# A change to a kernel

A Trainium2 kernel in Tile. Each change is traced through the code before it is run; then its result is given, and at the end why.

## The inputs

From the reference program:

~~~python
D_MODEL = 1024
BATCH = 1
SEQ = 256
DEPTH = 2
GRID_W = 64
CTX_LEN = 256
N_EVEN = (DEPTH + 1) // 2
N_ODD = DEPTH // 2
MOD_CHUNKS = 6
DN_HEADS = 4
DN_DK = 128
DN_DV = 128
DN_SHORT_CONV = 5
DN_CHUNK = 64
QK_W = DN_HEADS * DN_DK
V_W = DN_HEADS * DN_DV
QKV_W = 2 * QK_W + V_W
AB_W = 2 * 2 * DN_HEADS
Z_W = V_W
DN_W = V_W
FN_GROUPS = 4
FN_GROUP_W = 128
FN_W = FN_GROUPS * FN_GROUP_W
HYB_IN_W = QKV_W + AB_W + Z_W + FN_W
MIX_W = DN_W + FN_W
CONF_D = D_MODEL
CONF_K = 31
MOE_EXPERTS = 32
MOE_GROUPS = 8
EXPERTS_PER_GROUP = MOE_EXPERTS // MOE_GROUPS
MOE_GROUP_SCORE_K = 2
MOE_TOP_K = 2
MOE_FF = 512
NORM_EPS = 1e-6
POS_BASE = 10000.0
kernel_name = 'hybrid_deltanet_fnet_conformer_moe_dit'
_drawn_inputs = setup_inputs
def setup_inputs(seed: int = 0) -> dict:
    key = jax.random.key(seed)
    ks = jax.random.split(key, 28)
    f32 = jnp.float32
    d = D_MODEL
    def nrm(k, shape, scale):
        return jax.random.normal(k, shape, f32) * scale
    dt = jnp.exp(jax.random.uniform(ks[11], (N_EVEN, 2, DN_HEADS), f32, math.log(1e-3), math.log(1e-1)))
    return {
        'x': nrm(ks[0], (BATCH, SEQ, d), 1.0),
        'c': nrm(ks[1], (BATCH, d), 1.0),
        'ctx': nrm(ks[2], (BATCH, CTX_LEN, d), 1.0),
        'c_ctx': nrm(ks[3], (d,), 1.0),
        'ada_w': nrm(ks[4], (DEPTH, d, MOD_CHUNKS * d), 0.5 * d ** -0.5),
        'ada_b': nrm(ks[5], (DEPTH, MOD_CHUNKS * d), 0.02),
        'norm1_g': 1.0 + nrm(ks[6], (DEPTH, d), 0.05),
        'norm2_g': 1.0 + nrm(ks[7], (DEPTH, d), 0.05),
        'hyb_w_in': nrm(ks[8], (N_EVEN, d, HYB_IN_W), d ** -0.5),
        'dn_conv_w': nrm(ks[9], (N_EVEN, DN_SHORT_CONV, QKV_W), DN_SHORT_CONV ** -0.5),
        'dn_a_log': jnp.log(jax.random.uniform(ks[10], (N_EVEN, 2, DN_HEADS), f32, 1.0, 16.0)),
        'dn_dt_bias': dt + jnp.log(-jnp.expm1(-dt)),
        'dn_onorm_g': 1.0 + nrm(ks[12], (N_EVEN, DN_DV), 0.05),
        'hyb_w_out': nrm(ks[13], (N_EVEN, MIX_W, d), MIX_W ** -0.5),
        'conf_w1': nrm(ks[14], (N_ODD, d, 2 * CONF_D), d ** -0.5),
        'conf_b1': nrm(ks[15], (N_ODD, 2 * CONF_D), 0.02),
        'conf_dw_w': nrm(ks[16], (N_ODD, CONF_K, CONF_D), CONF_K ** -0.5),
        'conf_dw_b': nrm(ks[17], (N_ODD, CONF_D), 0.02),
        'conf_ln_g': 1.0 + nrm(ks[18], (N_ODD, CONF_D), 0.05),
        'conf_ln_b': nrm(ks[19], (N_ODD, CONF_D), 0.02),
        'conf_w2': nrm(ks[20], (N_ODD, CONF_D, d), CONF_D ** -0.5),
        'conf_b2': nrm(ks[21], (N_ODD, d), 0.02),
        'router_w': nrm(ks[22], (d, MOE_EXPERTS), d ** -0.5),
        'router_bias': nrm(ks[23], (MOE_EXPERTS,), 0.01),
        'moe_w_gate': nrm(ks[24], (DEPTH, MOE_EXPERTS, d, MOE_FF), d ** -0.5),
        'moe_w_up': nrm(ks[25], (DEPTH, MOE_EXPERTS, d, MOE_FF), d ** -0.5),
        'moe_w_down': nrm(ks[26], (DEPTH, MOE_EXPERTS, MOE_FF, d), MOE_FF ** -0.5),
        'final_g': 1.0 + nrm(ks[27], (d,), 0.05),
    }
def setup_inputs(seed=0):
    import zlib
    import numpy as np
    out = dict(_drawn_inputs(seed))
    spreads = {}
    factors = {'ctx': 2.998,
     'c_ctx': 4.466,
     'dn_onorm_g': 4.13,
     'conf_b1': 8.0,
     'conf_dw_b': 8.0,
     'conf_ln_g': 6.789,
     'conf_ln_b': 8.0,
     'conf_b2': 8.0}
    for name, (base, spread) in spreads.items():
        noise = np.random.default_rng([zlib.crc32(name.encode()), seed]).standard_normal(out[name].shape)
        drawn = base * np.exp(spread * noise) if base else spread * noise
        out[name] = jnp.asarray(drawn.astype(out[name].dtype))
    for name, factor in factors.items():
        out[name] = (out[name] * factor).astype(out[name].dtype)
    return out
~~~

## The kernel

This version passes the check below. Parts that the changes do not touch are left out, as marked.

~~~python
import math
from contextlib import ExitStack
import numpy as np
import concourse.bass as bass
import concourse.tile as tile
from concourse import mybir
F32 = mybir.dt.float32
I32 = mybir.dt.int32
AF = mybir.ActivationFunctionType
# ... lines 10 to 16 stand in the diff
T = 256
NH = 4
EPS = 1e-6
QSCALE = 128.0 ** -0.5
# ... lines 21 to 24 left out
def _layout(table, items):
    off = 0
    for name, n in items:
        table[name] = (off, off + n)
        off += n
    return off
LEVELS = (8, 16)
N_CM = _layout(CONST_COLS, [
    ("ident", 128), ("ones", 128), ("tlt", 128), ("slot", 128), ("fold", 128), ("sel2", 8), ("selab", 32),
    ("rank_l", 16), ("iota8", 8), ("pr", 16), ("pc", 256),
# ... lines 35 to 41 stand in the diff
    ("ada_b", 96), ("n1", 16), ("n2", 16), ("cw", 60), ("b1", 16), ("dww", 248), ("dwb", 8),
    ("lng", 8), ("lnb", 8), ("b2", 8), ("fin", 8),
])
N_ROW = _layout(ROW_COLS, [("rb", 32), ("alog", 8), ("dtb", 8), ("on", 128)])
def _consts():
    cm = np.zeros((P, N_CM), np.float32)
    cx = np.zeros((P, N_CX), np.float32)
    def put(name, a):
        c, tab = (cm, CONST_COLS) if name in CONST_COLS else (cx, MIX_COLS)
        lo, hi = tab[name]
        c[:, lo:hi] = np.asarray(a, np.float32).reshape(P, hi - lo)
    i = np.arange(P)
    r, q = i[:, None], i[None, :]
    same = (r // 64) == (q // 64)
    lt, gt, le, ge = (same & (r < q)), (same & (r > q)), (same & (r <= q)), (same & (r >= q))
    def two(f, b):
        return np.stack([f, b], 1)
# ... lines 59 to 63 left out
    put("ident", np.eye(P))
    put("lhs_d", two(gt, lt))
    put("rg_m", two(chunk(le), chunk(ge)))
    put("cum", two(le, ge))
    put("half", two(np.broadcast_to(r < 64, (P, P)), np.broadcast_to(r >= 64, (P, P))))
    put("strict", two(chunk(lt), chunk(gt)))
    put("incl", two(chunk(le), chunk(ge)) * QSCALE)
    a, b = (i % 32)[:, None], np.arange(32)[None, :]
    lev = []
    for s in LEVELS:
# ... lines 74 to 80 stand in the diff
    put("bd4", ((i % 32)[:, None] // 8) == np.arange(4)[None])
    put("tlt", r < q)
    put("ones", np.ones((P, P)))
    s2 = np.zeros((P, 8))
# ... lines 85 to 90 left out
    put("sel2", s2)
    put("selab", sab)
    t = np.arange(T)
    ang = 2 * np.pi * ((t[:, None] * t[None, :]) % T) / T
    put("cs", (np.cos(ang) / 16.0).reshape(2, P, T).transpose(1, 0, 2))
    put("ss", (np.sin(ang) / 16.0).reshape(2, P, T).transpose(1, 0, 2))
    angw = 2 * np.pi * ((i[:, None] * i[None, :]) % P) / P
    put("cw", np.cos(angw) / math.sqrt(128.0))
    put("sw", -np.sin(angw) / math.sqrt(128.0))
    put("slot", np.broadcast_to(i[None], (P, 128)))
    put("fold", (r == q % 64))
    ii, jj = np.arange(4)[:, None], np.arange(4)[None, :]
    put("rank_l", np.broadcast_to((jj < ii).reshape(1, 16), (P, 16)))
    put("iota8", np.broadcast_to(np.arange(8)[None] + 100.0, (P, 8)))
    quarter = D // 4
    omega = (1.0 / np.power(np.float32(10000.0), np.arange(quarter, dtype=np.float32) / np.float32(quarter))).astype(np.float32)
    def axis(n):
        an = np.arange(n, dtype=np.float32)[:, None] * omega[None, :]
        return np.concatenate([np.sin(an), np.cos(an)], -1)
    put("pr", axis(T // 64).T.reshape(4, P, 4).transpose(1, 0, 2))
    put("pc", axis(64).T.reshape(4, P, 64).transpose(1, 0, 2))
    return cm, cx
class Ring:
    def __init__(self, nc, plan):
        self.nc = nc
        self.plan = plan
        self.at = {}
        self.issued = 0
        self.queue = {}
        self.free = []
    def add(self, tiles):
        self.free = list(tiles) + self.free
        self.pump()
    def pump(self):
        while self.issued < len(self.plan):
            kind, src = self.plan[self.issued]
            if kind is None:
                self.nc.sync.dma_start(*src)
                self.issued += 1
                continue
            if not self.free:
                return
            t = self.free.pop(0)
            shp = list(src.shape)
            v = t if len(shp) == 2 else t.rearrange("p (a b) -> p a b", a=shp[1])
            self.nc.sync.dma_start(v, src)
            self.at[self.issued] = t
            self.queue.setdefault(kind, []).append(self.issued)
            self.issued += 1
    def can(self, kind, n):
        return len(self.queue.get(kind, ())) >= n
    def take(self, n, kind="w"):
        q = self.queue[kind]
        ids, self.queue[kind] = q[:n], q[n:]
        assert len(ids) == n
        return ids, [self.at[j] for j in ids]
    def done(self, ids):
        for i in ids:
            self.free.append(self.at.pop(i))
        self.pump()
    def state(self):
        return dict(self.at), self.issued, {k: list(v) for k, v in self.queue.items()}, list(self.free)
    def restore(self, st):
        self.at, self.issued, self.queue, self.free = dict(st[0]), st[1], {k: list(v) for k, v in st[2].items()}, list(st[3])
class Streams:
# ... lines 156 to 158 left out
    def add(self, gen, prio, ready=None):
        self.s.append([self.t if ready is None else ready, prio, len(self.s), gen])
    def run(self):
        while self.s:
            can = [x for x in self.s if x[0] <= self.t]
# ... lines 164 to 174 left out
def build(nc, tc, A, ctx, dbg=None):
    dbg = dbg or {}
    ve, se, ge, te = nc.vector, nc.scalar, nc.gpsimd, nc.tensor
    cst = ctx.enter_context(tc.tile_pool(name="cst", bufs=1))
    cm = cst.tile([P, N_CM], F32, name="cm")
    col = cst.tile([P, N_COL], F32, name="col")
    row = cst.tile([P, N_ROW], F32, name="row")
    xT = cst.tile([P, KT, T], F32, name="xT")
    cv = cst.tile([P, KT, 2], F32, name="cv")
    rw = cst.tile([P, KT, 32], F32, name="rw")
    mods = cst.tile([P, 2, 48], F32, name="mods")
    modc = cst.tile([P, 16], F32, name="modc")
    eps = cst.tile([P, 1], F32, name="eps")
    sil = cst.tile([P, KT, 62], F32, name="sil")
    cx = None
    def C(name, r=None, **kw):
        if name in CONST_COLS:
            lo, hi = CONST_COLS[name]
            v = cm[:, lo:hi]
        else:
            lo, hi = MIX_COLS[name]
            v = cx[:, lo:hi]
        return v.rearrange(r, **kw) if r else v
    def CC(name):
        lo, hi = COL_COLS[name]
        return col[:, lo:hi]
    def RR(name):
        lo, hi = ROW_COLS[name]
        return row[:, lo:hi]
    ident = C("ident")
    ones = C("ones")
    q = nc.sync
    q.dma_start(cv, A["cv"])
    q.dma_start(cm, A["cm"])
    q.dma_start(xT, A["xin"])
    q.dma_start(col, A["col"])
    ve.memset(eps, EPS)
    ge.memset(sil, 0.0)
    se.activation(sil[:, :, 30:32], cv, AF.Silu)
    def blk(ap, j):
        b = ap[:, 512 * j:512 * (j + 1)].rearrange("(k p) f -> p k f", p=P)
        return [b[:, 0:4], b[:, 4:8]]
    def rsqrt_bc(out, ps, scale):
        se.activation(out, ps, AF.Ln, bias=eps, scale=scale)
        se.activation(out, out, AF.Exp, scale=-0.5)
    def MOD(l, i):
        return mods[:, l, 8 * i:8 * i + 8]
    def wblk():
        ids, (a, b) = ring.take(2)
        va = a.rearrange("p (k f) -> p k f", k=4)
        vb = b.rearrange("p (k f) -> p k f", k=4)
        return ids, lambda k, lo, hi: (va if k < 4 else vb)[:, k % 4, lo:hi]
    def slots(name, n):
        pool = ctx.enter_context(tc.tile_pool(name=name, bufs=1, side=RIGHT, reuse_waits="tile"))
        return [pool.tile([P, 2048], F32, name=f"{name}_{i}") for i in range(n)]
    def expert_plan(l, e):
        out = []
        for w in (A["gate"], A["up"]):
            v = w[l, e].rearrange("(p k) f -> p (k f)", p=P)
            out += [v[:, 0:2048], v[:, 2048:4096]]
        for h in range(2):
            out.append(A["down"][l, e, 256 * h:256 * h + 256].rearrange("(k p) d -> p k d", p=P))
        return out
    with ExitStack() as c0:
        ma = c0.enter_context(tc.tile_pool(name="ma", bufs=1))
        h2 = c0.enter_context(tc.tile_pool(name="h2", bufs=2))
        pps = c0.enter_context(tc.tile_pool(name="pps", bufs=1, space=PSUM))
        cx = ma.tile([P, N_CX], F32, name="cx")
        wab = ma.tile([P, KT, 32], F32, name="wab")
# ... lines 244 to 266 stand in the diff
            add("w", expert_plan(0, e))
        for j in range(2):
            add("w", blk(A["conf_w1"], j) + blk(A["conf_w1"], j + 2))
        for j in range(2):
            add("w", blk(A["conf_w2"], j))
        for e in range(32):
# ... lines 273 to 278 stand in the diff
        vtm = ma.tile([P, NH, 4, 128], F32, name="vtm")
        ftm = ma.tile([P, 2, 512], F32, name="ftm")
# ... lines 281 to 293 stand in the diff
        cds = ma.tile([P, 2, 4, 8], F32, name="cds")
        sc4 = ma.tile([P, 4, NH, 8], F32, name="sc4")
        bp, necg, btl, qecg = (sc4[:, i] for i in range(4))
        ready = set()
# ... lines 298 to 311 stand in the diff
            for i in range(4):
                te.matmul(pm[:, 8 * i:8 * i + 8], sb[:, 128 * i:128 * i + 128], C("sel2"), start=True, stop=True)
            bias = CC("ada_b")[:, 0:16].rearrange("p (b i) -> p b i", i=4)
            src = pm[:, 0:32].rearrange("p (i b m) -> p b i m", i=4, m=2)
            ve.tensor_tensor(mods[:, 0, 0:16].rearrange("p (b i) -> p b i", i=4), src[:, :, :, 0], bias, op=ALU.add)
            ve.tensor_tensor(modc[:, 0:16].rearrange("p (b i) -> p b i", i=4), src[:, :, :, 1], bias, op=ALU.add)
# ... lines 318 to 343 stand in the diff
        def bt4(m, n=4):
            return m.unsqueeze(2).to_broadcast([m.shape[0], 2, n, m.shape[-1]])
        def hps(name):
            return pps.tile([P, 512], F32, name=name, tag="hd", bufs=4)
        def head(hd):
            dh = [slice(4 * d + hd, 4 * d + hd + 1) for d in range(2)]
            gv = gt_.rearrange("p t (d h) -> p d t h", d=2)[:, :, :, hd]
            bv = bt_.rearrange("p t (d h) -> p d t h", d=2)[:, :, :, hd]
            rg = h2.tile([P, 2, 4, 64], F32, name="rg", tag="A")
# ... lines 353 to 365 stand in the diff
                te.matmul(pkv[:, tt], kT[:, hd, 128 * tt:128 * tt + 128], kT[:, hd, 128 * tt:128 * tt + 128], start=True, stop=True)
            yield 1.4, 0.2
            pd = hps("pd")
            pdv = pd.rearrange("p (d t c) -> p d t c", d=2, t=4)
            for d in range(2):
                te.matmul(pd[:, 256 * d:256 * d + 256], C("lhs_d")[:, 128 * d:128 * d + 128], rg[:, d], start=True, stop=True)
# ... lines 372 to 386 stand in the diff
            ve.tensor_tensor(cmp_, C("d8").unsqueeze(1).to_broadcast([P, 8, 8]), cmp_, op=ALU.subtract)
            R = h2.tile([P, 8, 8, 8], F32, name="R", tag="A")
            ge.tensor_tensor(R, cmp_.unsqueeze(2).to_broadcast([P, 8, 8, 8]),
                             C("d8").unsqueeze(1).unsqueeze(3).to_broadcast([P, 8, 8, 8]), op=ALU.mult)
            yield 0.9, 7.0
            pA = hps("pA")
            te.matmul(pA, C("blk8"), R.rearrange("p s j c -> p (s j c)"), start=True, stop=True)
            pAv = pA.rearrange("p (d t j c) -> p d t j c", d=2, t=4, j=8)
            U8 = h2.tile([P, 2, 4, 8], F32, name="U8", tag="H")
            ve.tensor_copy(U8.rearrange("p d t c -> p (d t) c"), C("d8").unsqueeze(1).to_broadcast([P, 8, 8]))
            sub = h2.tile([P, 2, 4, 8], F32, name="sub", tag="I")
            for i in range(1, 8):
                for d in range(2):
                    c = i if d == 0 else 7 - i
                    js = slice(0, c + 1) if d == 0 else slice(c, 8)
                    ve.tensor_tensor(sub[:, d, :, js], pAv[:, d, :, js, c], U8[:, d, :, js], op=ALU.mult)
# ... lines 403 to 466 stand in the diff
                yield 0.0, 0.5
            pq = hps("pq")
            pqv = pq[:, 0:256].rearrange("p (t c) -> p t c", t=2)
            for tt in range(2):
                te.matmul(pqv[:, tt], kT[:, hd, 256 + 128 * tt:384 + 128 * tt], qT[:, hd, 128 * tt:128 * tt + 128], start=True, stop=True)
            Pm = h2.tile([P, 2, 2, 64], F32, name="Pm", tag=f"N{hd}", bufs=1)
            for hf in range(2):
                rs = slice(64 * hf, 64 * hf + 64)
                ve.tensor_tensor(Pm[rs], pqv[rs, :, rs].unsqueeze(1).to_broadcast([64, 2, 2, 64]), dI[rs], op=ALU.mult)
            yield 0.5, 0.1
            St = None
            for st in range(8):
                info = []
                for d in range(2):
                    g = st if d == 0 else ((3 - st) if st < 4 else (11 - st))
                    info.append((d, g, g // 2, slice(64 * (g % 2), 64 * (g % 2) + 64)))
                isx = st >= 4
                r_ = h2.tile([P, 128], F32, name="r_", tag=f"r{hd}", bufs=1)
                if st == 0:
                    for d, g, tt, rs in info:
                        ge.tensor_copy(r_[rs], vtm[rs, hd, tt])
                else:
                    px = hps("px")
                    for d, g, tt, rs in info:
                        te.matmul(px[rs, 0:128], kT[:, hd, 64 * g:64 * g + 64], St[:, d], start=True, stop=True)
                    for d, g, tt, rs in info:
                        ve.scalar_tensor_tensor(r_[rs], px[rs, 0:128], necg[rs, hd, st:st + 1], vtm[rs, hd, tt], op0=ALU.mult, op1=ALU.add)
                yield 0.35, 0.75
                pw = hps("pw")
                for d, g, tt, rs in info:
                    te.matmul(pw[rs, 0:128], U[rs, 4 * d + tt, :], r_[rs], start=True, stop=True)
                vn = h2.tile([P, 128], F32, name="vn", tag=f"vn{hd}", bufs=1)
                vt2 = h2.tile([P, 128], F32, name="vt2", tag=f"vt{hd}", bufs=1)
                if st < 7:
                    ve.tensor_scalar(vt2, pw[:, 0:128], btl[:, hd, st:st + 1], None, op0=ALU.mult)
                if isx:
                    se.activation(vn, pw[:, 0:128], AF.Copy, scale=bp[:, hd, st:st + 1])
                yield 0.35, 0.5
                So = St
                if st < 7:
# ... lines 507 to 513 stand in the diff
                        for d, g, tt, rs in info:
                            ve.scalar_tensor_tensor(Sn[:, d], St[:, d], cds[:, g % 2, tt, dh[d]], pS[:, 128 * d:128 * d + 128], op0=ALU.mult, op1=ALU.add)
                    St = Sn
                if isx:
                    po = hps("po")
                    for d, g, tt, rs in info:
                        te.matmul(po[rs, 0:128], Pm[rs, d, tt - 2, :], vn[rs], start=True, stop=True)
                    for d, g, tt, rs in info:
                        te.matmul(po[rs, 128:256], qT[:, hd, 64 * g - 256:64 * g - 192], So[:, d], start=True, stop=True)
                    o2 = h2.tile([P, 128], F32, name="o2", tag=f"o{hd}", bufs=1)
                    se.copy(o2, po[:, 0:128])
                    for d, g, tt, rs in info:
                        dst = onum[rs, tt - 2, 128 * hd:128 * hd + 128]
                        if st >= 6:
                            ge.tensor_tensor(o2[rs], o2[rs], dst, op=ALU.add)
                        ve.scalar_tensor_tensor(dst, po[rs, 128:256], qecg[rs, hd, st:st + 1], o2[rs], op0=ALU.mult, op1=ALU.add)
                yield (1.2 if isx else 0.6), 0.75
            ready.add(("o", hd))
        def bulk():
            c9 = ExitStack()
            pj = c9.enter_context(tc.tile_pool(name="pj", bufs=2))
            cid, (xc,) = ring.take(1)
            xc = xc.rearrange("p (k t) -> p k t", k=KT)
            for k in range(KT):
                xk = xT[:, k, :].rearrange("p (r c) -> p r c", c=64)
                if k < 4:
                    pos = C("pr")[:, 4 * k:4 * k + 4].unsqueeze(2).to_broadcast([P, 4, 64])
                else:
                    pos = C("pc")[:, 64 * (k - 4):64 * (k - 3)].unsqueeze(1).to_broadcast([P, 4, 64])
# ... lines 543 to 551 left out
            rsqrt_bc(rstd, ps, 1.0 / D)
            h = pj.tile([P, KT, 512], F32, name="h", bufs=1)
            for k in range(KT):
                for s in range(2):
                    sl = slice(256 * s, 256 * s + 256)
# ... lines 557 to 579 left out
            def gates_a():
                pab2 = pps.tile([P, 512], F32, name="pab2", tag="ada")
                for tt in range(4):
                    te.matmul(pab2[:, 16 * tt:16 * tt + 16], abs_[:, 128 * tt:128 * tt + 128], C("selab")[:, 0:16], start=True, stop=True)
                ab = ma.tile([P, 4, 16], F32, name="ab")
                ve.tensor_copy(ab, pab2[:, 0:64].rearrange("p (a b) -> p a b", a=4))
                ea = ma.tile([P, 8], F32, name="ea")
                sp = ma.tile([P, 4, 8], F32, name="sp")
                sp2 = ma.tile([P, 4, 8], F32, name="sp2")
                se.activation(bt_, ab[:, :, 8:16], AF.Sigmoid)
                se.activation(ea, RR("alog"), AF.Exp)
                ve.tensor_tensor(sp, ab[:, :, 0:8], RR("dtb").unsqueeze(1).to_broadcast([P, 4, 8]), op=ALU.add)
# ... lines 592 to 597 left out
                ve.scalar_tensor_tensor(gt_, sp, -1.0, ea.unsqueeze(1).to_broadcast([P, 4, 8]), op0=ALU.mult, op1=ALU.mult)
            def gates_b():
                gps = pps.tile([P, 512], F32, name="gps", tag="ada")
                cum = C("cum", "p (d c) -> p d c", d=2)
                tail = C("lhs_d", "p (d c) -> p d c", d=2)
                half = C("half", "p (d c) -> p d c", d=2)
# ... lines 604 to 606 left out
                for hf in range(2):
                    te.matmul(gps[:, 64 + 32 * hf:96 + 32 * hf], half[:, hf], gt_, start=True, stop=True)
                ecum = ma.tile([P, 2, 4, 8], F32, name="ecum")
# ... lines 610 to 617 left out
                for hf in range(2):
                    rs = slice(64 * hf, 64 * hf + 64)
                    for i in range(4):
                        ve.tensor_copy(sc4[rs, i, :, hf::2].rearrange("p h s -> p s h"), quad[rs, i, :, 0:4])
                        for tp in range(2):
                            s0_ = 2 * (1 - tp) + (1 - hf)
                            ve.tensor_copy(sc4[rs, i, :, s0_:s0_ + 5:4].rearrange("p h s -> p s h"), quad[rs, i, tp::2, 4:8])
            def conv(dst, ps_, tile_i, nseg):
                w5 = CC("cw").rearrange("p (j m) -> p j m", j=5)[:, :, tile_i]
                d3 = dst.rearrange("p (s t) -> p s t", s=nseg)
                p3 = ps_.rearrange("p (s t) -> p s t", s=nseg)
                se.activation(d3, p3, AF.Copy, scale=w5[:, 2:3])
                for j in (0, 1, 3, 4):
                    o = j - 2
                    a, b = max(0, -o), 256 - max(0, o)
                    ve.scalar_tensor_tensor(d3[:, :, a:b], p3[:, :, a + o:b + o], w5[:, j:j + 1], d3[:, :, a:b], op0=ALU.mult, op1=ALU.add)
            def l2(dst, n):
                sq = pj.tile([P, 512], F32, name="sql", tag="sq")
                se.activation(sq[:, 0:n], dst, AF.Square)
                ps_ = pps.tile([P, 512], F32, name="l2ps", tag="ada")
                te.matmul(ps_[:, 0:n], ones, sq[:, 0:n], start=True, stop=True)
                rs_ = pj.tile([P, 512], F32, name="l2r", tag="rstd", bufs=1)
# ... lines 640 to 656 stand in the diff
                    gates_a()
# ... lines 658 to 667 stand in the diff
                    S.add(head(1), 1)
                vT = pj.tile([P, 512], F32, name="vT", tag="vT", bufs=1)
                conv(vT, pp, 8 + hd, 2)
                se.activation(vT, vT, AF.Silu)
                yield 8.0, 4.0
                pt = pps.tile([P, 512], F32, name="ptv", tag="bulk", bufs=3)
                for tt in range(4):
# ... lines 675 to 701 stand in the diff
            cs2, ss2 = C("cs", "p (t c) -> p t c", t=2), C("ss", "p (t c) -> p t c", t=2)
            for g in range(4):
                pf = pps.tile([P, 512], F32, name="pf", tag="bulk", bufs=3)
                for i, m in enumerate((cs2, ss2)):
# ... lines 706 to 708 left out
                se.copy(gf, pf)
                yield 1.8, 0.6
                pf2 = pps.tile([P, 512], F32, name="pf2", tag="bulk", bufs=3)
                te.matmul(pf2[:, 0:256], C("cw"), gf[:, 0:256], start=True, stop=False)
                te.matmul(pf2[:, 0:256], C("sw"), gf[:, 256:512], start=False, stop=True)
                se.copy(mix[:, 4 + g, :], pf2[:, 0:256])
# ... lines 715 to 722 stand in the diff
                first, last = kt == 4, kt == NH - 1
                for kk in range(KT):
                    w = ws[kk // 4].rearrange("p (k f) -> p k f", k=4)[:, kt % 4, 128 * (kk % 4):128 * (kk % 4) + 128]
                    te.matmul(po[kk // 2][:, 256 * (kk % 2):256 * (kk % 2) + 256], w, mix[:, kt, :],
                              start=first and kk % 2 == 0, stop=last, skip_group_check=True)
            while not ring.can("w", 2):
                yield 0.0, 1.0
            ids, ws = ring.take(2)
            for kt in range(4, 8):
                out_k(kt, ws)
                yield 3.5, 0.0
            ring.done(ids)
            while not ring.can("w", 2):
                yield 0.0, 1.0
            ids, ws = ring.take(2)
            ssq = ma.tile([P, NH, 2], F32, name="ssq_o")
            for hd in range(NH):
                while ("o", hd) not in ready:
                    yield 0.0, 0.5
                for tt in range(2):
                    osq = h2.tile([P, 128], F32, name="osq", tag=f"r{hd}", bufs=1)
                    se.activation(osq, onum[:, tt, 128 * hd:128 * hd + 128], AF.Square, accum_out=ssq[:, hd, tt:tt + 1])
# ... lines 745 to 748 left out
                yield 0.0, 2.5
                pt = hps("pto")
                for tt in range(2):
                    te.transpose(pt[:, 128 * tt:128 * tt + 128], onum[:, tt, 128 * hd:128 * hd + 128], ident)
                se.copy(mix[:, hd, :], pt[:, 0:256])
                yield 0.1, 0.5
                out_k(hd, ws)
                yield 3.5, 0.0
            ring.done(ids)
            for kk in range(KT):
                ve.scalar_tensor_tensor(xT[:, kk, :], po[kk // 2][:, 256 * (kk % 2):256 * (kk % 2) + 256], MOD(0, 2)[:, kk:kk + 1], xT[:, kk, :], op0=ALU.mult, op1=ALU.add)
            yield 0.0, 0.0
        S.add(bulk(), 9)
        S.run()
    if "x1" in dbg:
        q.dma_start(A["x1"], xT)
        return
    ring.add(slots("rb", NR2))
    def moe(l):
        with ExitStack() as c1:
            mp = c1.enter_context(tc.tile_pool(name=f"mp{l}", bufs=1))
            pg = c1.enter_context(tc.tile_pool(name=f"pg{l}", bufs=2, space=PSUM))
# ... lines 771 to 774 left out
            with ExitStack() as c2:
# ... lines 776 to 800 left out
                for tt in range(2):
                    for hk in range(2):
                        pt = pg.tile([P, 512], F32, name="ptt", tag="gu", bufs=4)
                        for k in range(4):
                            te.transpose(pt[:, 128 * k:128 * k + 128], tT[:, 4 * hk + k, 128 * tt:128 * tt + 128], ident)
                        dst = ttok[:, tt].rearrange("t (k p) -> t p k", k=8)[:, 64 * hk:64 * hk + 64, :]
# ... lines 807 to 912 left out
            def down(us, hid, y, n, first, last):
                pt = pg.tile([P, 512], F32, name="pth", tag="tr")
# ... lines 915 to 935 left out
            def group(g, n, more):
# ... lines 937 to 962 left out
                for j in range(4):
                    ids, us = ring.take(6)
# ... lines 965 to 983 left out
            for g in range(8):
                rv = nc.values_load(cnt[0:1, g:g + 1], min_val=0, max_val=256)
                st = ring.state()
# ... lines 987 to 999 left out
    with ExitStack() as c3:
        wk1 = c3.enter_context(tc.tile_pool(name="wk1", bufs=1))
        s1 = c3.enter_context(tc.tile_pool(name="s1", bufs=2))
        pc = c3.enter_context(tc.tile_pool(name="pc", bufs=4, space=PSUM))
# ... lines 1004 to 1019 left out
        b1 = CC("b1")
        for jb in range(2):
            vid, wv = wblk()
            gid, wg = wblk()
            for i in range(4):
                kt = 4 * jb + i
                pu = pc.tile([P, 512], F32, name="pu1", tag="pu")
# ... lines 1027 to 1055 left out
        for jb in range(2):
            ids, w = wblk()
            for i in range(4):
                kk = 4 * jb + i
                pu = pc.tile([P, 512], F32, name="pu1", tag="pu")
# ... lines 1061 to 1085 left out
def host_arrays(i):
# ... lines 1087 to 1104 left out
    row = np.zeros((P, N_ROW), f)
# ... lines 1106 to 1119 left out
def kernel(**inputs):
# ... lines 1121 to 1124 left out
    A = {n: nc.dram_tensor(n, a.shape, mybir.dt.from_np(a.dtype), kind="ExternalInput").ap() for n, a in arrays.items()}
    A["y"] = nc.dram_tensor("y", (P, KT, T), F32, kind="ExternalOutput").ap()
# ... lines 1127 to 1132 left out
~~~

## The check

Each version is built for the chip and then run in the instruction-level simulator with its race detector on. The run must end, and the outputs must be finite and agree with the reference within bounds. A version can fail by a data race, a semaphore race, a deadlock, NaN or inf, wrong values, a read of memory that it has not written, or a refusal by the build. The simulator fills memory that was never written with NaN and refuses most reads of bytes that still belong to an earlier tile. Tile gives a tile its slot at its first write; tiles of one tag take their slots in the order in which the code first writes them, while other ready work may be reordered; a deadlock over slots is found when the kernel is built.

## Change 1, to the kernel above

~~~diff
--- before.py
+++ after.py
@@ -10,7 +10,8 @@
 ALU = mybir.AluOpType
 PSUM = bass.MemoryType.PSUM
 RIGHT = "right"
-NR1, NRX, NR2 = 4, 3, 10
+ADA_LAT = 2.6
+NR1, NRX, NR2 = 3, 3, 10
 P = 128
 D = 1024
 KT = 8
@@ -35,7 +36,7 @@
 ])
 N_CX = _layout(MIX_COLS, [
     ("lhs_d", 256), ("rg_m", 128), ("cum", 256), ("half", 256), ("strict", 128), ("incl", 128),
-    ("lev", 64 * len(LEVELS)), ("bd8", 64), ("blk8", 128), ("d8", 8), ("bd4", 4),
+    ("lev", 256 * len(LEVELS)), ("diag", 128), ("off", 128), ("bd8", 64), ("blk8", 128), ("d8", 8), ("bd4", 4),
     ("cs", 512), ("ss", 512), ("cw", 128), ("sw", 128),
 ])
 N_COL = _layout(COL_COLS, [
@@ -74,7 +75,11 @@
         low = ((a // (2 * s)) == (b // (2 * s))) & ((a // s) % 2 == 1) & ((b // s) % 2 == 0)
         up = ((a // (2 * s)) == (b // (2 * s))) & ((a // s) % 2 == 0) & ((b // s) % 2 == 1)
         lev.append(two(low, up))
-    put("lev", np.stack(lev, 1))
+    blk = i // 32
+    own = (blk[:, None, None] == np.arange(4)[None, :, None])
+    put("lev", np.stack([np.stack([(m[:, d][:, None, :] & own).reshape(P, P) for d in range(2)], 1) for m in lev], 1))
+    put("diag", blk[:, None] == blk[None, :])
+    put("off", (blk[:, None] ^ 1) == blk[None, :])
     put("bd8", ((i % 64)[:, None] // 8) == (np.arange(64)[None] // 8))
     put("blk8", (r // 8) == (q // 8))
     put("d8", (i % 8)[:, None] == np.arange(8)[None])
@@ -244,23 +249,19 @@
         ge.memset(wab, 0.0)
         wi = A["hyb_w_in"]
         sbc = ma.tile([P, D], F32, name="sbc")
-        def adat(l, jp):
-            r0 = (0 if l == 0 else 4096) + 256 * jp
-            return A["ada_t"][r0:r0 + 256].rearrange("(j p) c -> p j c", p=P)
         plan = []
         def add(kind, units):
             plan.extend((kind, u) for u in units)
+        def blk2(ap, j):
+            return [ap[:, 512 * j + 256 * u:512 * j + 256 * u + 256].rearrange("(k p) f -> p k f", p=P) for u in range(2)]
         add("w", [A["ctxin"]])
         for j in range(4):
             add("w", blk(A["ada_a"], j))
-        add(None, [(cx, A["cx"]), (row, A["row"]), (rw, A["rw"]), (sbc, A["cbc"]),
-                   (wab[:, :, 0:16], wi[:, 1536:1552].rearrange("(k p) f -> p k f", p=P))])
-        n_ada = [(0, j) for j in range(16)] + [(1, j) for j in range(24)]
-        def add_a(n):
-            add("a", [adat(*n_ada.pop(0)) for _ in range(n)])
-        for src, n in ((blk(wi, 1), 1), (blk(wi, 2), 2), (blk(wi, 0), 5), (blk(wi[:, 2064:], 0), 6), (blk(wi[:, 1552:], 0), 26)):
+        add(None, [(sbc, A["cbc"]), (row, A["row"]), (wab[:, :, 0:16], wi[:, 1536:1552].rearrange("(k p) f -> p k f", p=P))])
+        add("w", blk2(wi, 1))
+        add(None, [(cx, A["cx"]), (rw, A["rw"])])
+        for src in (blk2(wi, 2), blk2(wi, 0), blk2(wi[:, 2064:], 0), blk2(wi[:, 1552:], 0)):
             add("w", src)
-            add_a(n)
         wo = [blk(A["hyb_w_out"], j) for j in range(2)]
         add("w", [wo[0][1], wo[1][1], wo[0][0], wo[1][0]])
         for e in range(32):
@@ -273,6 +274,8 @@
             add("w", expert_plan(1, e))
         ring = Ring(nc, plan)
         ring.add(slots("ra", NR1))
+        (at,) = slots("rc", 1)
+        aring = Ring(nc, [("a", A["ada_t"][128 * j:128 * j + 128]) for j in range(80)])
         S = Streams()
         kT = ma.tile([P, NH, 512], F32, name="kT")
         qT = ma.tile([P, NH, 256], F32, name="qT")
@@ -281,13 +284,8 @@
         ztm = ma.tile([P, 2, 512], F32, name="ztm")
         onum = ma.tile([P, 2, 512], F32, name="onum")
         mix = ma.tile([P, KT, 256], F32, name="mix")
-        kzb = [ma.tile([P, 2, 4, 128], F32, name=f"kz{i}") for i in range(NH)]
-        for i in range(NH):
-            ge.memset(kzb[i][64:128, 0], 0.0)
-            ge.memset(kzb[i][0:64, 1], 0.0)
+        ktm = ma.tile([P, NH, 4, 128], F32, name="ktm")
         Ub = [ma.tile([P, 8, 64], F32, name=f"Ub{i}") for i in range(NH)]
-        for i in range(NH):
-            ge.memset(Ub[i], 0.0)
         gt_ = ma.tile([P, 4, 8], F32, name="gt_")
         bt_ = ma.tile([P, 4, 8], F32, name="bt_")
         quad = ma.tile([P, 4, 4, 8], F32, name="quad")
@@ -298,14 +296,14 @@
         def ada_first(pool):
             pa = pps.tile([P, 512], F32, name="pa", tag="ada")
             for bi in range(4):
-                ids, w = wblk()
                 for r in range(2):
+                    ids, (w,) = ring.take(1)
+                    w = w.rearrange("p (k f) -> p k f", k=4)
                     for g in range(4):
-                        k = 2 * g + r
-                        te.matmul(pa[32 * g:32 * g + 32, :], sil[:, k, 30 - 2 * bi:62 - 2 * bi], w(k, 0, 512),
+                        te.matmul(pa[32 * g:32 * g + 32, :], sil[:, 4 * r + g, 30 - 2 * bi:62 - 2 * bi], w[:, g],
                                   start=(bi == 0 and r == 0), stop=(bi == 3 and r == 1))
-                ring.done(ids)
-                yield 2.0, 0.0
+                    ring.done(ids)
+                    yield 1.0, 1.9
             sb = pool.tile([P, 512], F32, name="adasb", tag="rstd", bufs=1)
             se.copy(sb, pa)
             pm = pps.tile([P, 512], F32, name="pm", tag="ada")
@@ -318,26 +316,22 @@
             yield 1.2, 0.5
         def ada_rest():
             se.activation(sbc, sbc, AF.Silu)
-            for n in range(40):
-                while not ring.can("a", 1):
-                    yield 0.0, 1.0
-                l, jp = (0, n) if n < 16 else (1, n - 16)
-                ids, (w,) = ring.take(1, "a")
-                for i in range(2):
-                    j = (16 if l == 0 else 0) + 2 * jp + i
-                    if n % 3 == 2:
-                        pr = w[:, D * i:D * i + D]
-                        ge.tensor_tensor(pr, w[:, D * i:D * i + D], sbc, op=ALU.mult)
-                        se.activation(pr, pr, AF.Copy, accum_out=mods[:, l, j:j + 1])
-                    else:
-                        jk = w[:, D * i:D * i + D]
-                        ve.scalar_tensor_tensor(jk, w[:, D * i:D * i + D], 1.0, sbc, op0=ALU.mult, op1=ALU.mult, accum_out=mods[:, l, j:j + 1])
-                ring.done(ids)
-                yield 0.0, 4.0
-            ve.tensor_tensor(mods[:, 0, 16:48], mods[:, 0, 16:48], CC("ada_b")[:, 16:48], op=ALU.add)
+            aring.add([at[:, 0:1024], at[:, 1024:2048]])
+            for n in range(80):
+                l, j = (0, 16 + n) if n < 32 else (1, n - 32)
+                ids, (w,) = aring.take(1, "a")
+                if n % 3 == 2:
+                    ge.tensor_tensor(w, w, sbc, op=ALU.mult)
+                    se.activation(w, w, AF.Copy, accum_out=mods[:, l, j:j + 1])
+                else:
+                    ve.scalar_tensor_tensor(w, w, 1.0, sbc, op0=ALU.mult, op1=ALU.mult, accum_out=mods[:, l, j:j + 1])
+                aring.done(ids)
+                if n == 7:
+                    ve.tensor_tensor(mods[:, 0, 16:24], mods[:, 0, 16:24], CC("ada_b")[:, 16:24], op=ALU.add)
+                yield 0.0, ADA_LAT
+            ve.tensor_tensor(mods[:, 0, 24:48], mods[:, 0, 24:48], CC("ada_b")[:, 24:48], op=ALU.add)
             ve.tensor_tensor(mods[:, 1], mods[:, 1], CC("ada_b")[:, 48:96], op=ALU.add)
-            ready.add("mods")
-        lev = C("lev", "p (l d c) -> p l d c", l=len(LEVELS), d=2)
+        lev = C("lev", "p (l d b c) -> p l d b c", l=len(LEVELS), d=2, b=4)
         rgm = C("rg_m", "p (d c) -> p d c", d=2)
         stm = C("strict", "p (d c) -> p d c", d=2)
         icm = C("incl", "p (d c) -> p d c", d=2)
@@ -353,13 +347,11 @@
             ge.tensor_tensor(rg, gv.unsqueeze(3).to_broadcast([P, 2, 4, 64]), bt4(rgm), op=ALU.mult)
             mb = h2.tile([P, 2, 4, 64], F32, name="mb", tag="B")
             ge.tensor_tensor(mb, bv.unsqueeze(3).to_broadcast([P, 2, 4, 64]), bt4(stm), op=ALU.mult)
-            kz = kzb[hd]
+            kz = ktm[:, hd]
             pt = hps("ptk")
             for tt in range(4):
                 te.transpose(pt[:, 128 * tt:128 * tt + 128], kT[:, hd, 128 * tt:128 * tt + 128], ident)
-            for hf in range(2):
-                rs = slice(64 * hf, 64 * hf + 64)
-                se.copy(kz[rs, hf], pt[rs, :].rearrange("p (a b) -> p a b", a=4))
+            se.copy(kz, pt.rearrange("p (a b) -> p a b", a=4))
             pk = hps("pk")
             pkv = pk.rearrange("p (t c) -> p t c", t=4)
             for tt in range(4):
@@ -372,15 +364,14 @@
             dec = h2.tile([P, 2, 4, 64], F32, name="dec", tag="C")
             se.activation(dec, pdv, AF.Exp)
             dI = h2.tile([P, 2, 2, 64], F32, name="dI", tag=f"D{hd}", bufs=1)
-            dS = h2.tile([P, 2, 4, 64], F32, name="dS", tag="E")
-            ge.tensor_tensor(dS, dec, mb, op=ALU.mult)
+            AT = mb
+            ge.tensor_tensor(AT, dec, mb, op=ALU.mult)
             ge.tensor_tensor(dI, dec[:, :, 2:4], bt4(icm, 2), op=ALU.mult)
-            AT = h2.tile([P, 2, 4, 64], F32, name="AT", tag="F")
             for hf in range(2):
                 rs = slice(64 * hf, 64 * hf + 64)
-                ve.tensor_tensor(AT[rs], pkv[rs, :, rs].unsqueeze(1).to_broadcast([64, 2, 4, 64]), dS[rs], op=ALU.mult)
+                ve.tensor_tensor(AT[rs], pkv[rs, :, rs].unsqueeze(1).to_broadcast([64, 2, 4, 64]), AT[rs], op=ALU.mult)
             A8 = AT.rearrange("p d t c -> p (d t) c")
-            tmp = h2.tile([P, 8, 64], F32, name="tmp", tag="B")
+            tmp = h2.tile([P, 8, 64], F32, name="tmp", tag="C")
             ge.tensor_tensor(tmp, A8, C("bd8").unsqueeze(1).to_broadcast([P, 8, 64]), op=ALU.mult)
             cmp_ = h2.tile([P, 8, 8], F32, name="cmp_", tag="G")
             ve.tensor_reduce(cmp_, tmp.rearrange("p s (b c) -> p s c b", b=8), axis=mybir.AxisListType.X, op=ALU.add)
@@ -403,64 +394,54 @@
                     ve.tensor_reduce(U8[:, d, :, c], sub[:, d, :, js], axis=mybir.AxisListType.X, op=ALU.add)
             Uc = h2.tile([P, 8, 32], F32, name="Uc", tag="J")
             Tc = h2.tile([P, 8, 32], F32, name="Tc", tag="K")
-            Vc = h2.tile([P, 8, 32], F32, name="Vc", tag="L")
+            Ad = h2.tile([P, 8, 2, 64], F32, name="Ad", tag="X", bufs=1)
+            Ao = h2.tile([P, 8, 2, 64], F32, name="Ao", tag="Y", bufs=1)
+            for dst, m in ((Ad, "diag"), (Ao, "off")):
+                ge.tensor_tensor(dst, A8.unsqueeze(2).to_broadcast([P, 8, 2, 64]),
+                                 C(m, "p (h c) -> p h c", h=2).unsqueeze(1).to_broadcast([P, 8, 2, 64]), op=ALU.mult)
+            Vx = h2.tile([P, 8, 4, 32], F32, name="Vx", tag="Z", bufs=1)
             ve.tensor_tensor(Uc.rearrange("p s (b c) -> p s b c", b=4),
                              U8.rearrange("p d t c -> p (d t) c").unsqueeze(2).to_broadcast([P, 8, 4, 8]),
                              C("bd4").unsqueeze(1).unsqueeze(3).to_broadcast([P, 8, 4, 8]), op=ALU.mult)
             ve.transpose(Tc.rearrange("p s c -> p (s c)"), Uc.rearrange("p s c -> p (s c)"))
             yield 0.9, 4.5
+            def wide(name):
+                return hps(name)[:, 0:256].rearrange("p (s c) -> p s c", s=8)
             for li in range(len(LEVELS)):
-                pv = hps("pv")
-                pvv = pv[:, 0:256].rearrange("p (s c) -> p s c", s=8)
+                pv = wide("pv")
                 for st in range(8):
-                    for b in range(4):
-                        rs = slice(32 * b, 32 * b + 32)
-                        cs_ = slice(32 * (b % 2), 32 * (b % 2) + 32)
-                        te.matmul(pvv[rs, st], A8[rs, st, cs_], Tc[rs, st, :], start=True, stop=True)
-                ve.tensor_tensor(Vc.rearrange("p (d t) c -> p d t c", d=2), pvv.rearrange("p (d t) c -> p d t c", d=2),
-                                 bt4(lev[:, li]), op=ALU.mult)
-                yield 2.3, 0.6
-                pu = hps("pu")
-                puv = pu[:, 0:256].rearrange("p (s c) -> p s c", s=8)
+                    te.matmul(pv[:, st], Ad[:, st], Tc[:, st], start=True, stop=True)
+                for d in range(2):
+                    ve.tensor_tensor(Vx[:, 4 * d:4 * d + 4], pv[:, 4 * d:4 * d + 4].unsqueeze(2).to_broadcast([P, 4, 4, 32]),
+                                     lev[:, li, d].unsqueeze(1).to_broadcast([P, 4, 4, 32]), op=ALU.mult)
+                yield 0.6, 1.3
+                pu = wide("pu")
                 for st in range(8):
-                    for b in range(4):
-                        rs = slice(32 * b, 32 * b + 32)
-                        te.matmul(puv[rs, st], Vc[rs, st, :], Uc[rs, st, :], start=True, stop=True)
-                ve.tensor_tensor(Uc, Uc, puv, op=ALU.subtract)
+                    te.matmul(pu[:, st], Vx[:, st], Uc[:, st], start=True, stop=True)
+                ve.tensor_tensor(Uc, Uc, pu, op=ALU.subtract)
                 ve.transpose(Tc.rearrange("p s c -> p (s c)"), Uc.rearrange("p s c -> p (s c)"))
-                yield 2.3, 0.9
-            def pair(s, hf):
-                b0, b1 = 2 * hf, 2 * hf + 1
-                return (b0, b1) if s < 4 else (b1, b0)
+                yield 0.6, 0.9
             U = Ub[hd]
             for b in range(4):
                 rs = slice(32 * b, 32 * b + 32)
                 ge.tensor_copy(U[rs, :, 32 * (b % 2):32 * (b % 2) + 32], Uc[rs])
-            pv = hps("pv")
-            pvv = pv[:, 0:256].rearrange("p (s c) -> p s c", s=8)
+            pv = wide("pv")
             for st in range(8):
-                for hf in range(2):
-                    b0, b1 = pair(st, hf)
-                    r0, r1 = slice(32 * b0, 32 * b0 + 32), slice(32 * b1, 32 * b1 + 32)
-                    te.matmul(pvv[r1, st], A8[r0, st, 32 * (b1 % 2):32 * (b1 % 2) + 32], Tc[r0, st, :], start=True, stop=True)
+                te.matmul(pv[:, st], Ao[:, st], Tc[:, st], start=True, stop=True)
+            ve.tensor_tensor(Vx, pv.unsqueeze(2).to_broadcast([P, 8, 4, 32]),
+                             C("off", "p (b c) -> p b c", b=4).unsqueeze(1).to_broadcast([P, 8, 4, 32]), op=ALU.mult)
+            yield 0.6, 1.3
+            pu = wide("pu")
+            for st in range(8):
+                te.matmul(pu[:, st], Vx[:, st], Uc[:, st], start=True, stop=True)
             for b in range(4):
                 rs = slice(32 * b, 32 * b + 32)
-                ds = slice(0, 4) if b % 2 == 1 else slice(4, 8)
-                ve.tensor_copy(Vc[rs, ds, :], pvv[rs, ds, :])
-            yield 1.2, 0.7
-            pu = hps("pu")
-            puv = pu[:, 0:256].rearrange("p (s c) -> p s c", s=8)
-            for st in range(8):
-                for hf in range(2):
-                    b0, b1 = pair(st, hf)
-                    r0, r1 = slice(32 * b0, 32 * b0 + 32), slice(32 * b1, 32 * b1 + 32)
-                    te.matmul(puv[r0, st], Vc[r1, st, :], Uc[r1, st, :], start=True, stop=True)
-            for b in range(4):
-                rs = slice(32 * b, 32 * b + 32)
-                ds = slice(0, 4) if b % 2 == 0 else slice(4, 8)
                 o = 32 * (1 - b % 2)
-                ve.tensor_scalar(U[rs, ds, o:o + 32], puv[rs, ds, :], -1.0, None, op0=ALU.mult)
-            yield 1.2, 0.8
+                if b < 2:
+                    ve.tensor_scalar(U[rs, :, o:o + 32], pu[rs], -1.0, None, op0=ALU.mult)
+                else:
+                    se.activation(U[rs, :, o:o + 32], pu[rs], AF.Copy, scale=-1.0)
+            yield 0.6, 0.8
             if hd + 2 < NH:
                 S.add(head(hd + 2), hd + 2)
             while ("q", hd) not in ready or ("v", hd) not in ready:
@@ -507,7 +488,7 @@
                     pS = hps("pS")
                     Sn = h2.tile([P, 2, 128], F32, name="Sn", tag=f"S{hd}")
                     for d, g, tt, rs in info:
-                        te.matmul(pS[:, 128 * d:128 * d + 128], kz[:, g % 2, tt], vt2, start=True, stop=True)
+                        te.matmul(pS[:, 128 * d:128 * d + 128], kz[rs, tt], vt2[rs], start=True, stop=True)
                     if st == 0:
                         se.copy(Sn, pS[:, 0:256].rearrange("p (d c) -> p d c", d=2))
                     else:
@@ -640,17 +621,22 @@
                 rsqrt_bc(rs_[:, 0:n], ps_[:, 0:n], 1.0)
                 ve.tensor_tensor(dst, dst, rs_[:, 0:n], op=ALU.mult)
             def wnext():
-                while not ring.can("w", 2):
+                while not ring.can("w", 1):
                     yield 0.0, 1.0
-                return wblk()
+                ids, (w,) = ring.take(1)
+                return ids, w.rearrange("p (k f) -> p k f", k=KT)
             def proj_head(w, hd, n):
                 pp = pps.tile([P, 512], F32, name="pp", tag="bulk", bufs=3)
+                o = 128 * (hd % 2)
                 for k in range(KT):
-                    te.matmul(pp[:, 0:n], w(k, 128 * hd, 128 * hd + 128), h[:, k, 512 - n:512], start=k == 0, stop=k == KT - 1)
+                    te.matmul(pp[:, 0:n], w[:, k, o:o + 128], h[:, k, 512 - n:512], start=k == 0, stop=k == KT - 1)
                 return pp
-            ids, w = yield from wnext()
             for hd in range(NH):
+                if hd % 2 == 0:
+                    ids, w = yield from wnext()
                 pp = proj_head(w, hd, 512)
+                if hd % 2 == 1:
+                    ring.done(ids)
                 conv(kT[:, hd], pp, 4 + hd, 2)
                 se.activation(kT[:, hd], kT[:, hd], AF.Silu)
                 if hd == 0:
@@ -658,10 +644,12 @@
                 if hd == 1:
                     gates_b()
                 yield 7.0, 0.0
-            ring.done(ids)
-            ids, w = yield from wnext()
             for hd in range(NH):
+                if hd % 2 == 0:
+                    ids, w = yield from wnext()
                 pp = proj_head(w, hd, 512)
+                if hd % 2 == 1:
+                    ring.done(ids)
                 l2(kT[:, hd], 512)
                 if hd == 1:
                     S.add(head(0), 0)
@@ -675,27 +663,29 @@
                     te.transpose(pt[:, 128 * tt:128 * tt + 128], vT[:, 128 * tt:128 * tt + 128], ident)
                 se.copy(vtm[:, hd], pt.rearrange("p (a b) -> p a b", a=4))
                 ready.add(("v", hd))
-            ring.done(ids)
-            ids, w = yield from wnext()
             for hd in range(NH):
+                if hd % 2 == 0:
+                    ids, w = yield from wnext()
                 pp = proj_head(w, hd, 256)
+                if hd % 2 == 1:
+                    ring.done(ids)
                 conv(qT[:, hd], pp[:, 0:256], hd, 1)
                 se.activation(qT[:, hd], qT[:, hd], AF.Silu)
                 yield 3.5, 0.0
-            ring.done(ids)
             for hd in range(NH):
                 l2(qT[:, hd], 256)
                 ready.add(("q", hd))
             yield 2.0, 0.0
             for dst, fn in ((ftm, AF.Copy), (ztm, AF.Silu)):
-                ids, w = yield from wnext()
-                for tt in range(2):
+                for u in range(2):
+                    ids, w = yield from wnext()
                     pp = pps.tile([P, 512], F32, name="pp", tag="bulk", bufs=3)
-                    for k in range(KT):
-                        te.matmul(pp, h[:, k, 256 + 128 * tt:384 + 128 * tt], w(k, 0, 512), start=k == 0, stop=k == KT - 1)
-                    se.activation(dst[:, tt], pp, fn)
-                    yield 7.0, 0.0
-                ring.done(ids)
+                    for tt in range(2):
+                        for k in range(KT):
+                            te.matmul(pp[:, 256 * tt:256 * tt + 256], h[:, k, 256 + 128 * tt:384 + 128 * tt], w[:, k], start=k == 0, stop=k == KT - 1)
+                        yield 3.5, 0.0
+                    se.activation(dst[:, :, 256 * u:256 * u + 256], pp.rearrange("p (t f) -> p t f", t=2), fn)
+                    ring.done(ids)
             for tt in range(2):
                 zz = ztm[:, tt].rearrange("p (h c) -> p h c", h=NH)
                 ge.tensor_tensor(zz, zz, RR("on").unsqueeze(1).to_broadcast([P, NH, 128]), op=ALU.mult)
@@ -715,8 +705,6 @@
                 yield 0.9, 0.0
             c9.close()
             ring.add(slots("rx", NRX))
-            while "mods" not in ready:
-                yield 0.0, 1.0
             po = [pps.tile([P, 512], F32, name=f"po{i}", tag="bulk", bufs=3) for i in range(3)]
             po.append(pps.tile([P, 512], F32, name="po3", tag="ada"))
             def out_k(kt, ws):
~~~

### Trace

1. Inventory, in diff order.
 - Constants: `ADA_LAT`, `NR1` 4→3. `lev` goes 128→512 columns; `diag` and `off` are new, 128 each.
 - Plan: half-width `blk2` units, and `cx`/`rw` load after `blk2(wi, 1)`. `slots("rc", 1)` and `aring` are new.
 - `kzb` (zero-padded) becomes `ktm`, and the `Ub` memsets go.
 - `ada_first` takes one unit at a time. `ada_rest` uses `aring`; the "mods" flag goes.
 - `head`: `AT = mb` (tag B), `tmp` moves to tag C, and `Ad`/`Ao`/`Vx` get tags X/Y/Z with `bufs=1`. The level matmuls become full K.
 - `pS` matmul is now K=64. Projections use 256-column units. The wait on "mods" is removed.

2. Constant shapes. `m[:, d][:, None, :]` is [128,1,32] and `own` is [128,4,1], giving [128,4,32] → 128×128. Two d and two levels give 512 columns = 256*2. `diag` and `off` are 128×128. These agree.

3. Space per partition. `cx` +2560 B; ra −8192, rc +8192; kz −8192. Tags E, F, L −10240; X, Y, Z +12288. Net −3584 B. The later right side holds 3+1+3+10 = 17 slots, as 4+3+10 did. No growth.

4. Are `sbc`, `row`, `wab`, `cx` loaded before use? Three slots take ctxin and ada units 1, 2. `done` of ctxin issues unit 3, and `done` of units 1 to 5 issues 4 to 8. `done` of unit 6 passes the three unslotted loads and issues the first `wi` unit; `done` of unit 7 issues the second and then `cx`, `rw`. `gates_b`, the first printed `cx` data reader, comes later. Where `ada_rest` is added is left out.

5. `ada_first`: unit r holds k = 4r..4r+3, and `sil[:, 4 * r + g]` meets `w[:, g]`. Each quadrant g sums k = g and 4+g, and sel2 adds the quadrants. Start falls only on bi=0, r=0 per quadrant. The sum is the same.

6. `ada_rest`: rows 128*j for j to 79 make 10240 = 4096+6144. n=0..7 writes columns 16..23, and the bias follows at n==7. `MOD(0, 2)` is columns 16..23, read at the end of `bulk`. Eight trips have about 21 units of latency of their own, against far more stream time in the projections. The two halves of `at` rotate, and the `take` at n=79 finds its entry. Nothing fails in the printed lines.

7. In-place `AT`: `ge.tensor_tensor(AT, dec, mb)` has the same elements in and out. Tag B has 2 slots, one per live head. `dec` is last read by `dI`, traced before `tmp`; tag C serves two heads. `Ub`: four copies and four negated blocks together write both 32-column halves on all partitions, so the memset is not missed.

8. Solver algebra. `Ad[:, st]` is [P,128] with only same-block entries, so `pv` row m contracts only its block. `Vx` masked to its own block keeps `pu` block-local. `Ao` with `off` exchanges neighbouring blocks. For the wrong direction A is strictly triangular, so that block is zero. The values agree.

9. Are one-slot tags X, Y, Z safe across heads? Numbering from the old file: old line 666 is `if hd == 1:`, 667 is `S.add(head(0), 0)`, 668 is `S.add(head(1), 1)`. Both heads are added together, with readiness at the same t.

10. Running the streams, taking a yield as (busy, latency) and the lowest prio first; the selection lines are left out. From t=0, with bulk ready at 4.0:
 - h0 `yield 1.4, 0.2` to 1.4, h1 to 2.8.
 - h0 `yield 0.9, 7.0` to 3.7 (ready 10.7), h1 to 4.6 (ready 11.6).
 - bulk runs about 8, to 12.6.
 - h0 allocates `Ad`, `Ao`, `yield 0.9, 4.5`, to 13.5; h1 does the same, to 14.4.
 - Then h0 level-0 `pv`, h1 level-0 `pv`, h0 `pu`, h1 `pu`, h0 level-1 `pv`.

11. Slots over that order.
 - h1's `Ad` (tag X, one slot) gets its slot only after the last read of h0's `Ad`.
 - That read is h0's level-1 `te.matmul(pv[:, st], Ad[:, st], Tc[:, st], ...)`, writing a fresh `hps("pv")` tile of tag "hd".
 - Tiles of tag "hd" are first written in code order, so h0's level-1 `pv` follows h1's level-0 `pv`.
 - h1's level-0 `pv` reads h1's `Ad`.
 The circle: h1 `Ad` → h0 level-1 `pv` → h1 level-0 `pv` → h1 `Ad`. The four "hd" slots do not open it, because order, not count, is what binds.

12. Could another interleaving escape? Suppose h1 lags enough that its level-0 `pv` comes after h0's level-1 `pv`. h1's `Vx` (tag Z) still waits for h0's final `pu`, about 8.7 units after h0's level-0 `pv`. h1's own `pu`, which reads `Vx`, must be traced after that. Starting together, with 1.4 or 0.9 busy per segment, the heads lack such a lag. The old shared solver tags had 2 slots, and long-lived ones were per head (`D{hd}`), so two live heads never shared one. The reordering of other ready work does not help, since the tag order is fixed.

13. `pS`: `te.matmul(pS[:, 128 * d:...], kz[rs, tt], vt2[rs])` now runs as row tiles 0..63 and 64..127, back to back, into one bank and all four quadrants. The Trainium skill's PSUM page states that TensorE writes from different row tiles of one tiling mode into one bank × quadrant raise a collision. The former zero-padded full-K form had one row tile. `pw` keeps its two row tiles in different quadrants, so it differs. This is a second fault, met only when the kernel runs.

14. Projections: `o = 128 * (hd % 2)` with one unit per two heads; `done` follows the last matmul. For `ftm`/`ztm`, columns 256*tt in one bank are two successive complete groups, so the later start costs nothing.

15. Weighing. The slot cycle of step 11 is found at build time and so precedes the bank conflict of step 13. It rests on the two heads being interleaved, which their joint start and yields indicate. Forecast: the build reports a deadlock over the one-slot tags; failing that, a PSUM conflict at `pS`.

Verdict before the run: it deadlocks (chance of passing: 9 in 100).

### Result

The version deadlocked.

~~~text
DeadlockException: Deadlock detected!
Tile mb_916 (needed by I-917, InstTensorTensor from kernel.py::349) is waiting for a slot of tag 'B' of pool 'h2' (bufs=2); all of that tag's slots are held by mb_480, mb_901.
Tile Ad_637 (needed by I-639, InstTensorTensor from kernel.py::400) is waiting for a slot of tag 'X' of pool 'h2' (bufs=1); all of that tag's slots are held by Ad_595.
Tile Ao_638 (needed by I-640, InstTensorTensor from kernel.py::400) is waiting for a slot of tag 'Y' of pool 'h2' (bufs=1); all of that tag's slots are held by Ao_596.
If the tiles on a line above must be live at the same time, raise bufs= for their tag or give some of them another tag.
  line 1115, in kernel: with tile.TileContext(nc) as tc:
~~~

## Trying a fix

Steps 10 and 11 found it: `Ad_637` and `Ao_638` wait behind `Ad_595` and `Ao_596`, tags X and Y. `mb_916` follows, since a stalled solver holds `mb_480`. Step 12 covers Z. Two heads need slots without much new space; `pS` of step 13 needs two banks.

~~~diff
--- before.py
+++ after.py
@@ -395,10 +395,8 @@
             Uc = h2.tile([P, 8, 32], F32, name="Uc", tag="J")
             Tc = h2.tile([P, 8, 32], F32, name="Tc", tag="K")
-            Ad = h2.tile([P, 8, 2, 64], F32, name="Ad", tag="X", bufs=1)
-            Ao = h2.tile([P, 8, 2, 64], F32, name="Ao", tag="Y", bufs=1)
-            for dst, m in ((Ad, "diag"), (Ao, "off")):
-                ge.tensor_tensor(dst, A8.unsqueeze(2).to_broadcast([P, 8, 2, 64]),
-                                 C(m, "p (h c) -> p h c", h=2).unsqueeze(1).to_broadcast([P, 8, 2, 64]), op=ALU.mult)
-            Vx = h2.tile([P, 8, 4, 32], F32, name="Vx", tag="Z", bufs=1)
+            Ad = h2.tile([P, 8, 2, 64], F32, name="Ad", tag="X")
+            ge.tensor_tensor(Ad, A8.unsqueeze(2).to_broadcast([P, 8, 2, 64]),
+                             C("diag", "p (h c) -> p h c", h=2).unsqueeze(1).to_broadcast([P, 8, 2, 64]), op=ALU.mult)
+            Vx = [h2.tile([P, 4, 4, 32], F32, name=f"Vx{d}", tag="AC"[d]) for d in range(2)]
             ve.tensor_tensor(Uc.rearrange("p s (b c) -> p s b c", b=4),
                              U8.rearrange("p d t c -> p (d t) c").unsqueeze(2).to_broadcast([P, 8, 4, 8]),
@@ -413,10 +411,10 @@
                     te.matmul(pv[:, st], Ad[:, st], Tc[:, st], start=True, stop=True)
                 for d in range(2):
-                    ve.tensor_tensor(Vx[:, 4 * d:4 * d + 4], pv[:, 4 * d:4 * d + 4].unsqueeze(2).to_broadcast([P, 4, 4, 32]),
+                    ve.tensor_tensor(Vx[d], pv[:, 4 * d:4 * d + 4].unsqueeze(2).to_broadcast([P, 4, 4, 32]),
                                      lev[:, li, d].unsqueeze(1).to_broadcast([P, 4, 4, 32]), op=ALU.mult)
                 yield 0.6, 1.3
                 pu = wide("pu")
                 for st in range(8):
-                    te.matmul(pu[:, st], Vx[:, st], Uc[:, st], start=True, stop=True)
+                    te.matmul(pu[:, st], Vx[st // 4][:, st % 4], Uc[:, st], start=True, stop=True)
                 ve.tensor_tensor(Uc, Uc, pu, op=ALU.subtract)
                 ve.transpose(Tc.rearrange("p s c -> p (s c)"), Uc.rearrange("p s c -> p (s c)"))
@@ -426,13 +424,17 @@
                 rs = slice(32 * b, 32 * b + 32)
                 ge.tensor_copy(U[rs, :, 32 * (b % 2):32 * (b % 2) + 32], Uc[rs])
+            Ao = h2.tile([P, 8, 2, 64], F32, name="Ao", tag="X")
+            ge.tensor_tensor(Ao, A8.unsqueeze(2).to_broadcast([P, 8, 2, 64]),
+                             C("off", "p (h c) -> p h c", h=2).unsqueeze(1).to_broadcast([P, 8, 2, 64]), op=ALU.mult)
             pv = wide("pv")
             for st in range(8):
                 te.matmul(pv[:, st], Ao[:, st], Tc[:, st], start=True, stop=True)
-            ve.tensor_tensor(Vx, pv.unsqueeze(2).to_broadcast([P, 8, 4, 32]),
-                             C("off", "p (b c) -> p b c", b=4).unsqueeze(1).to_broadcast([P, 8, 4, 32]), op=ALU.mult)
+            for d in range(2):
+                ve.tensor_tensor(Vx[d], pv[:, 4 * d:4 * d + 4].unsqueeze(2).to_broadcast([P, 4, 4, 32]),
+                                 C("off", "p (b c) -> p b c", b=4).unsqueeze(1).to_broadcast([P, 4, 4, 32]), op=ALU.mult)
             yield 0.6, 1.3
             pu = wide("pu")
             for st in range(8):
-                te.matmul(pu[:, st], Vx[:, st], Uc[:, st], start=True, stop=True)
+                te.matmul(pu[:, st], Vx[st // 4][:, st % 4], Uc[:, st], start=True, stop=True)
             for b in range(4):
                 rs = slice(32 * b, 32 * b + 32)
@@ -486,13 +488,14 @@
                 So = St
                 if st < 7:
-                    pS = hps("pS")
+                    pS = [hps("pS") for _ in range(2)]
                     Sn = h2.tile([P, 2, 128], F32, name="Sn", tag=f"S{hd}")
                     for d, g, tt, rs in info:
-                        te.matmul(pS[:, 128 * d:128 * d + 128], kz[rs, tt], vt2[rs], start=True, stop=True)
+                        te.matmul(pS[d][:, 0:128], kz[rs, tt], vt2[rs], start=True, stop=True)
                     if st == 0:
-                        se.copy(Sn, pS[:, 0:256].rearrange("p (d c) -> p d c", d=2))
+                        for d in range(2):
+                            se.copy(Sn[:, d], pS[d][:, 0:128])
                     else:
                         for d, g, tt, rs in info:
-                            ve.scalar_tensor_tensor(Sn[:, d], St[:, d], cds[:, g % 2, tt, dh[d]], pS[:, 128 * d:128 * d + 128], op0=ALU.mult, op1=ALU.add)
+                            ve.scalar_tensor_tensor(Sn[:, d], St[:, d], cds[:, g % 2, tt, dh[d]], pS[d][:, 0:128], op0=ALU.mult, op1=ALU.add)
                     St = Sn
                 if isx:
~~~

Each solving head now holds at most one slot of each two-slot tag: `Ad`, then `Ao`, in X; the `Vx` halves follow `R` in A and `tmp` in C. A third head enters only after a solver ends. X takes 8192 bytes where X, Y and Z took 12288, so space falls. Each `pS` direction gets its own bank, within four "hd" slots. Left are faults the deadlock hid, in values or races. Chance of passing: 82 in 100.

The patched version passed the check.

The run confirms that two live heads fit the tags and that the numbers hold; it was not run on a chip. The patch cures the slot cycle and keeps the full-K solver. It gives up building `Ao` early: `Ao` now shares the two slots of tag X with the `Ad` tiles and can be written only when one of them is free. The message names neither `Vx` nor `pS`: the halves in A and C and the two banks were tested only together with the rest, so neither is proven alone.

## Why change 1 failed

The deciding rule is tag order plus slot release: tiles of one tag are first written in code order, and a one-slot tag frees its slot only after the last use of its tile. The first half is stated in the description of the check. Before the change the solver's shared tags had two slots for two live heads, and long-lived tiles had a tag per head, so on these tags neither of the two solving heads had to wait for a reader of the other.

On a chip. The build stops while the instructions are being ordered, so no program exists and nothing reaches a chip.

The trace in hindsight. The forecast was right, and step 11 decided it with the exact circle through tags X and "hd". Recounting the space sum, row counts, stream times and the 8.7 units finds them right. Step 4 has one false detail: `pump` issues entries of kind `None` without a slot, so the three unslotted loads go out in the `done` of unit 5, right after unit 8 is issued, and the `done` of unit 6 issues only the first `wi` unit. The loads are earlier than the step said, so its conclusion stands. Step 10 rested on the left-out selection lines of `Streams`. The result supports its interleaving, because a second `Ad` was waiting while the first was held. The `mb` line was not foreseen; it is likely a consequence of the same block. Step 13's second fault, `kz[rs, tt]` against `vt2[rs]` as two row tiles into one bank, was never run: the build stopped before it, and the patched version gives each direction its own `pS` tile.

To carry over. When a change gives interleaved generator streams a tag with fewer slots than the streams that hold it at once, follow the last reader of a held slot to the tile it writes. If the waiting stream writes a tile of that same tag earlier in code order, from data that needs the held slot, the order is a cycle.
